# A change to a kernel

A Trainium2 kernel in raw Bass. Each change is traced through the code before it is run; then its result is given, and at the end why.

## The inputs

From the reference program:

~~~python
D_MODEL = 1024
BATCH = 1
SEQ = 256
DEPTH = 2
M_HEADS = 4
M_QK_DIM = 128
M_V_DIM = 256
M_QK_WIDTH = M_HEADS * M_QK_DIM
M_V_WIDTH = M_HEADS * M_V_DIM
M_CHUNK = 64
CONV_K = 4
A_Q_HEADS = 16
A_KV_HEADS = 4
A_HEAD_DIM = 64
A_GROUP = A_Q_HEADS // A_KV_HEADS
A_Q_WIDTH = A_Q_HEADS * A_HEAD_DIM
A_KV_WIDTH = A_KV_HEADS * A_HEAD_DIM
WINDOW = 128
N_BUCKETS = 32
MAX_DISTANCE = 128
D_FF = 4 * D_MODEL
EPS = 1e-6
IN_SIZES = (2 * M_QK_WIDTH, M_V_WIDTH, M_V_WIDTH, M_HEADS, M_HEADS,
            A_Q_WIDTH, A_KV_WIDTH, A_KV_WIDTH, D_MODEL, D_MODEL)
N_IN = sum(IN_SIZES)
DEPTH_2 = 1
HEAD_DIM = 64
N_HEADS_MOBA = 8
N_HEADS_SB = 8
W_MOBA = N_HEADS_MOBA * HEAD_DIM
W_SB = N_HEADS_SB * HEAD_DIM
MOBA_BLOCK = 256
MOBA_TOPK = 3
Q_CHUNK = 128
PEER_HEADS = 8
PEER_NKEYS = 128
PEER_N_EXPERTS = PEER_NKEYS * PEER_NKEYS
PEER_QDIM = 256
PEER_HALF = PEER_QDIM // 2
PEER_TOPK = 16
PEER_TOK_CHUNK = 128
RMS_EPS = 1e-6
IN_WIDTH = sum(IN_SPLITS)
_drawn_inputs = setup_inputs
def setup_inputs(seed=0):
    out = dict(first_inputs(seed))
    for name, value in second_inputs(seed + 1).items():
        if name != "x":
            out[name + "_2"] = value
    return out
def setup_inputs(seed=0):
    import zlib
    import numpy as np
    out = dict(_drawn_inputs(seed))
    spreads = {}
    factors = {'conv_b': 3.53,
     'b_igate': 64.0,
     'attn_sinks': 3.911,
     'norm1_g_2': 3.935,
     'norm2_g_2': 17.102,
     'final_norm_g_2': 27.971}
    for name, (base, spread) in spreads.items():
        noise = np.random.default_rng([zlib.crc32(name.encode()), seed]).standard_normal(out[name].shape)
        drawn = base * np.exp(spread * noise) if base else spread * noise
        out[name] = __import__('jax').numpy.asarray(drawn.astype(out[name].dtype))
    for name, factor in factors.items():
        out[name] = (out[name] * factor).astype(out[name].dtype)
    return out
~~~

## The kernel

This version passes the check below. Parts that the changes do not touch are left out, as marked.

~~~python
from contextlib import ExitStack, contextmanager
import numpy as np
import concourse.bass as bass
from concourse import mybir
F32 = mybir.dt.float32
F32R = mybir.dt.float32r
U32 = mybir.dt.uint32
I32 = mybir.dt.int32
ALU = mybir.AluOpType
ACT = mybir.ActivationFunctionType
X = mybir.AxisListType.X
P = 128
D, SEQ, DEPTH = 1024, 256, 2
TT = SEQ // P
KT = D // P
# ... lines 16 to 19 left out
A_HEADS, A_KV, A_DH = 16, 4, 64
GROUP = A_HEADS // A_KV
# ... lines 22 to 28 left out
P_HEADS, P_KEYS, P_TOP = 8, 128, 16
HP = 2 * P_HEADS
SLOTS = P_HEADS * P_TOP
# ... lines 32 to 40 left out
def route_after(g):
    first = {1: 3, 2: 11}.get(g, P_TOP * (g - 2) + 4)
# ... lines 43 to 50 left out
SIGNALS = {
# ... lines 52 to 66 left out
    "s_ready": "weighted", "num_done": "times the values", "num_ready": "and in memory", "num_ssq": "its sum of squares",
    "den_part": "a step of the denominators", "den_abs": "max(|den|, exp(-m))", "den_rec": "one over it",
    "num_norm": "a step of the heads' norm", "num_factor": "the factor of a head's numerators",
    "mo_sig": "the output gate", "hm_ready": "a head's output",
# ... lines 71 to 76 stand in the diff
    "ff_turned": "the first of the MLP's middle, transposed, in PSUM", "ff_sq": "squares of the MLP's middle", "ff_hi": "their rounded part",
    "ff_lo": "and the rest", "mlp_added": "a part of the MLP is on the residual stream",
    "g_loaded": "a norm's weights are here", "x_fin": "the first block's output",
    "dist": "a step of the distances", "alibi": "a head's slope times distance", "moba_bias": "without the future",
# ... lines 81 to 112 left out
PARAM_ROWS = [("conv_w", 64), ("conv_b", 16)]
N_PARAMS = sum(rows for _, rows in PARAM_ROWS)
def in_columns(of):
    rows = [np.asarray(of[name]).reshape(-1, P) for name, _ in PARAM_ROWS] + [np.asarray(of["mlstm_norm_g"]).reshape(-1, P)]
# ... lines 117 to 138 left out
        elif name in t_in:
# ... lines 140 to 142 left out
        elif name in f_of:
# ... lines 144 to 157 left out
        elif name in t_in:
# ... lines 159 to 187 left out
NU = len(layer_units())
NU, NU2 = len(layer_units()), len(second_units())
# ... lines 190 to 199 left out
    def mark(self, name, key=0, by=1):
        assert (name, self.scope, key) not in self.where, (name, key)
        self.total[name] = self.total.get(name, 0) + by
        self.where[name, self.scope, key] = self.total[name]
        return by
    def at(self, name, key=0, scope=None):
        return self.known.where[name, self.scope if scope is None else scope, key] if self.known else 1
# ... lines 207 to 211 left out
    def unit(self, u):
        return DEPTH * NU + u if self.scope == "second" else self.scope * NU + u
def build(nc, A, out, known):
    counts = Counts(known)
    ctx = ExitStack()
    at, mark = counts.at, counts.mark
    S = {name: ctx.enter_context(nc.semaphore(name)) for name in SIGNALS}
    with ctx:
# ... lines 220 to 224 left out
        xa_hi, xa_lo = sb("xa_hi", [P, KT, SEQ], F32R), sb("xa_lo", [P, KT, SEQ], F32R)
# ... lines 226 to 232 left out
        columns = sb("columns", [P, N_COLUMNS])
# ... lines 234 to 244 left out
        def view(name, at, size):
            assert at + size <= ARENA, (name, at + size)
            used[name] = (at, size)
            return arena[:, at:at + size]
        raw = [view(f"raw{s}", s * UNIT, UNIT) for s in range(RAW_RING)]
        o = RAW_RING * UNIT
        bias = view("bias", o, 16 * 256).rearrange("p (h c) -> p h c", h=A_HEADS)
# ... lines 252 to 258 stand in the diff
        gates = view("gates", o, 8 * SEQ)[0:M_HEADS, :].rearrange("p (r t) -> p r t", r=8)
        o += TT * M_HEADS * VW
        CW = SEQ + CONV_K - 1
        mqk = view("mqk", o, KT * CW).rearrange("p (k t) -> p k t", k=KT)
        sig = mqk[:, :, 0:SEQ]
        pT = view("pT", o, 3 * 512).rearrange("p (c h k) -> p c h k", c=3, h=GROUP)
        o += KT * CW
        qk = view("qk", o, KT * SEQ).rearrange("p (k t) -> p k t", k=KT)
        lg = view("lg", o, GROUP * 384).rearrange("p (h c) -> p h c", h=GROUP)
        o += KT * SEQ
        mo = view("mo", o, TT * D).rearrange("p (t d) -> p t d", t=TT)
        o += TT * D
        ga = view("ga", o, KT * SEQ).rearrange("p (k t) -> p k t", k=KT)
        zw = view("zw", o, M_HEADS * 384).rearrange("p (h c) -> p h c", h=M_HEADS)
        sq = view("sq", o, 4 * 512).rearrange("p (b c) -> p b c", b=4)
        o += KT * SEQ
        gb = view("gb", o, KT * SEQ).rearrange("p (k t) -> p k t", k=KT)
        sm = view("sm", o, 2 * 384).rearrange("p (b c) -> p b c", b=2)
# ... lines 277 to 283 stand in the diff
        acc = [ctx.enter_context(nc.psum_tensor(f"acc{b}", [P, 512], F32)) for b in range(4)]
        att = [ctx.enter_context(nc.psum_tensor(f"att{b}", [P, 512], F32)) for b in range(4)]
        units, units2 = layer_units(), second_units()
        at_unit = {(n, i): k for k, (n, i, _) in enumerate(units)}
# ... lines 288 to 293 left out
        for name, rows in PARAM_ROWS:
# ... lines 295 to 345 left out
        def unit_dma(sp, u):
            g = counts.unit(u)
            src = A["units2"][u * P:(u + 1) * P, :] if counts.scope == "second" else A["units"][counts.scope, u * P:(u + 1) * P, :]
# ... lines 349 to 351 left out
        def sync_program(sp):
# ... lines 353 to 358 left out
            for l in range(DEPTH):
                counts.scope = l
                for u, unit in enumerate(units):
# ... lines 362 to 369 left out
                    elif unit == ("wo", 0, "T"):
                        sp.wait_ge(S["turned"], at("turned", ("hm", KT - 1)))
                        sp.dma_start(g_mlp, rows_of(A["norm_mlp_g"][l:l + 1, :])).then_inc(S["g_loaded"], mark("g_loaded", "mlp", 16))
                        after = A["norm_mix_g"][l + 1:l + 2, :] if l + 1 < DEPTH else A["norm1_g_2"]
# ... lines 374 to 398 left out
        def split_hi(act, u):
            g = counts.unit(u)
            s = SLOT[g]
            if USER[g] is not None:
                act.wait_ge(S["unit_done"], USER[g] + 1)
            act.wait_ge(S[f"w_loaded{s}"], at(f"w_loaded{s}", u))
            nc.scalar.copy(w_hi[:, s, :], raw[s]).then_inc(S["hi_ready"], 1)
        def split_lo(dve, u):
            s = SLOT[counts.unit(u)]
            dve.wait_ge(S["hi_ready"], counts.unit(u) + 1)
            nc.vector.tensor_tensor(w_lo[:, s, :], raw[s], w_hi[:, s, :].bitcast(F32), ALU.subtract).then_inc(S["lo_ready"], 1)
        def passes(out_, lh, ll, rh, rl, first, last):
# ... lines 411 to 419 stand in the diff
                    m = passes(banks[0][:, n_ * SEQ:(n_ + 1) * SEQ], h[:, k, n_ * P:(n_ + 1) * P],
                               lw[:, k, n_ * P:(n_ + 1) * P], xh[:, k, :], xl[:, k, :], k == 0, k == 7)
            m.then_inc(S["unit_done"], mark("unit_done", key))
        def unit_y(banks, s, xh, xl, key, turned=None):
            h, lw = whi(s, "F"), wlo(s, "F")
            for b in range(2):
                for n_ in range(2):
                    for k in range(4):
                        kk = 4 * b + k
                        if turned and n_ == 0:
                            nc.tensor.wait_ge(S["x_lo"], at("x_lo", (turned, kk | 1)))
                        m = passes(banks[b][:, n_ * SEQ:(n_ + 1) * SEQ], h[:, kk, n_ * P:(n_ + 1) * P],
                                   lw[:, kk, n_ * P:(n_ + 1) * P], xh[:, kk, :], xl[:, kk, :], k == 0, k == 3)
            m.then_inc(S["unit_done"], mark("unit_done", key))
# ... lines 434 to 441 left out
        def half_t(banks, s, xh, xl, t, k0, first, last, ks=range(4)):
# ... lines 443 to 448 left out
        def by_tile(pe, operands, ua, k0, first, last, tag, between=lambda t: None, normed=None):
            for t in range(TT):
                for n_, u in enumerate((ua, ua + 1)):
                    b, s, xh, xl = operands(u, t == 0)
                    if normed:
                        pe.wait_ge(S["x_lo"], at("x_lo", (normed, t, n_)))
                    half_t(b, s, xh, xl, t, k0[n_], first[n_], last[n_], range(3))
                    if n_ == 1:
                        between(t)
                    m = half_t(b, s, xh, xl, t, k0[n_], first[n_], last[n_], range(3, 4))
                    if t == 0:
# ... lines 460 to 467 stand in the diff
        eps_d, eps_v, idle, zero_all, idle_dve = small[:, 240:242], small[:, 242:250], small[:, 251:252], small[:, 252:253], small[:, 253:254]
        junk = hn
        def norm_act(act, tag, t):
# ... lines 471 to 479 left out
            else:
                act.wait_ge(S["emptied_dve"], at("emptied_dve", ("wo" if tag == "mlp" else "mix", 2 + t)))
            nc.scalar.activation(junk[:, t, :], x_res[:, t, :], ACT.Square, scale=D ** -0.5, accum_out=ssq[:, t:t + 1]).then_inc(
# ... lines 483 to 511 left out
        def turn_pe(pe, src, tag, ready, kts=KT):
            for t in range(TT):
                pe.wait_ge(S[ready[t][0]], at(*ready[t]))
                for k in range(kts):
                    m = nc.tensor.transpose(att[k // 2][:, (k % 2) * SEQ + t * P:(k % 2) * SEQ + (t + 1) * P],
                                            src(k, t), ident[:])
                    if t == TT - 1:
                        m.then_inc(S["turned"], mark("turned", (tag, k)))
        def turn_act(act, dst_hi, tag, scale, kts=KT):
            for k in range(kts):
                act.wait_ge(S["turned"], at("turned", (tag, k | 1)))
                ps = att[k // 2][:, (k % 2) * SEQ:(k % 2 + 1) * SEQ]
                nc.scalar.activation(dst_hi[:, k, :], ps, ACT.Copy, scale=scale(k)).then_inc(S["x_hi"], mark("x_hi", (tag, k)))
        def turn_dve(dve, dst_hi, dst_lo, tag, scale, kts=KT):
            for k in range(kts):
                dve.wait_ge(S["x_hi"], at("x_hi", (tag, k | 1)))
                ps = att[k // 2][:, (k % 2) * SEQ:(k % 2 + 1) * SEQ]
                nc.vector.scalar_tensor_tensor(dst_lo[:, k, :], ps, scale(k), dst_hi[:, k, :].bitcast(F32),
                                                   ALU.mult, ALU.subtract).then_inc(S["x_lo"], mark("x_lo", (tag, k)))
# ... lines 531 to 535 left out
        mx, negm, sums, esink, rinv = (small[:, 60 + 8 * i:68 + 8 * i] for i in range(5))
# ... lines 537 to 554 left out
        for i in range(4):
            BEFORE["gb", i], BEFORE["bm", i], BEFORE["ba", i] = [("ga", i)], [("gb", i)], [("bm", i)]
        BEFORE["wo", 0], BEFORE["wo", 2] = [("ba", 0), ("ba", 1)], [("ba", 2), ("ba", 3)]
        BEFORE["up", 0], BEFORE["down", 0] = [("wo", 1)], [("wo", 3), ("up", 1)]
# ... lines 559 to 564 stand in the diff
            def step(u, first_time=True):
                name, i, kind = units[u]
                if first_time:
# ... lines 568 to 574 left out
                xh, xl = (xb_hi, xb_lo) if name in ("bm", "wo", "down") else (xa_hi, xa_lo)
# ... lines 576 to 622 left out
            def scores(j):
                if j == 0:
                    pe.wait_ge(S["num_ready"], at("num_ready", (3, 1)))
                    emptied(pe, "ak", 0)
# ... lines 627 to 665 stand in the diff
            if l == 0:
                tile_pe(pe, "mix", 0)
            for u, (name, i, kind) in enumerate(units):
# ... lines 669 to 674 left out
                    by_tile(pe, step, u, (0, 4), (True, False), (False, True), "wo", lambda t: tile_pe(pe, "mlp", 0) if t == 1 else None)
                elif (name, i) == ("up", 0):
                    by_tile(pe, step, u, (0, 4), (True, False), (False, True), "up", lambda t: tile_pe(pe, "mlp", 1) if t == 0 else None, "mlp")
                elif (name, i) == ("down", 14):
                    by_tile(pe, step, u, (4, 4), (False, False), (True, True), "down",
# ... lines 680 to 693 stand in the diff
                    gate_columns()
                elif (name, i) == ("aq", 1):
                    kq(0)
# ... lines 697 to 701 left out
                    num_product(1)
                    kq(3)
                elif (name, i) == ("av", 0):
# ... lines 705 to 735 stand in the diff
            def unit(name, i):
                act.wait_ge(S["unit_done"], at("unit_done", ("u", at_unit[name, i])))
            def gate_split():
                act.wait_ge(S["gate_loaded"], at("gate_loaded"))
                nc.scalar.copy(gate_hi, gate_raw[:]).then_inc(S["gate_hi"], mark("gate_hi"))
            def gate_softplus():
                act.wait_ge(S["gate_nabs"], at("gate_nabs"))
                nc.scalar.activation(g_e, g_n, ACT.Exp).then_inc(S["gate_exp"], mark("gate_exp"))
                act.wait_ge(S["gate_exp"], at("gate_exp"))
                nc.scalar.activation(g_e, g_e, ACT.Ln, bias=1.0).then_inc(S["gate_ln"], mark("gate_ln"))
            def gate_enm():
                act.wait_ge(S["gate_m"], at("gate_m"))
                nc.scalar.activation(g_m, g_m, ACT.Exp).then_inc(S["gate_enm"], mark("gate_enm"))
# ... lines 749 to 753 left out
            def decay_exp():
                act.wait_ge(S["z_masked"], at("z_masked", 1))
                nc.scalar.activation(zw, zw, ACT.Exp).then_inc(S["w_ready"], mark("w_ready"))
            def num_take(h):
                for t in range(TT):
                    act.wait_ge(S["num_done"], at("num_done", (h, t)))
                    nc.scalar.copy(num[:, t, h, :], att[t][:, 0:VW]).then_inc(S["num_ready"], mark("num_ready", (h, t)))
# ... lines 761 to 768 left out
            def probs(j):
                for t in range(TT):
                    act.wait_ge(S["negm_ready"], at("negm_ready", (j, t)))
                    for g in range(GROUP):
                        piece = lg[:, g, 0:P] if t == 0 else lg[:, g, P:3 * P]
# ... lines 774 to 781 stand in the diff
                for c in range(3):
# ... lines 783 to 788 stand in the diff
            def take(name, i):
                b = BANKS[name, i]
                if name == "mqk":
                    unit(name, i)
                    nc.scalar.copy(mqk[:, 2 * i:2 * i + 2, CONV_K - 1:CW], b[0][:].rearrange("p (n t) -> p n t", n=2)).then_inc(
                        S["emptied_act"], mark("emptied_act", (name, i)))
                elif name == "aq":
                    unit(name, i)
                    nc.scalar.mul(aq[:, 2 * i:2 * i + 2, :], b[0][:].rearrange("p (n t) -> p n t", n=2), A_DH ** -0.5).then_inc(
                        S["emptied_act"], mark("emptied_act", (name, i)))
                elif name == "av":
                    unit(name, i)
                    nc.scalar.copy(av, b[0][:].rearrange("p (t v) -> p t v", t=TT)).then_inc(
# ... lines 802 to 810 left out
                elif name == "up":
                    k0 = 4 * (i // 2 % 2) + 2 * (i % 2)
                    if i < 2:
                        act.wait_ge(S["ff_turned"], at("ff_turned", i))
                    else:
                        act.wait_ge(S["emptied_dve"], at("emptied_dve", (name, i)))
# ... lines 817 to 819 left out
                    if i >= 4:
                        act.wait_ge(S["unit_done"], at("unit_done", ("u", at_unit["down", 2 * (i // 2 - 2) + 1])))
                    nc.scalar.copy(xb_hi[:, k0:k0 + 2, :], sq[:, 2 + i % 2, :].rearrange("p (n t) -> p n t", n=2)).then_inc(
# ... lines 823 to 827 left out
            split_hi(act, 2)
            norm_act(act, "mix", 1)
            tile_act(act, xa_hi, "mix", 1)
# ... lines 831 to 843 stand in the diff
                    gate_softplus()
                elif (name, i) == ("mv", 3):
                    gate_enm()
# ... lines 847 to 853 left out
                    num_take(1)
                elif (name, i) == ("av", 0):
                    num_take(2)
# ... lines 857 to 885 stand in the diff
                    tile_act(act, xa_hi, "mlp", 0)
                    split_hi(act, at_unit["up", 2])
                    norm_act(act, "mlp", 1)
# ... lines 889 to 891 left out
        def mlp_add(dve, layer, half, t):
            with counts.within(layer):
                if t == 0:
                    dve.wait_ge(S["tile_done"], at("tile_done", ("down", half)))
                else:
                    dve.wait_ge(S["unit_done"], counts.unit(at_unit["down", 14 + half]) + 1)
                piece = x_res[:, t, 512 * half:512 * half + 512]
                nc.vector.tensor_tensor(piece, BANKS["down", 14 + half][t][:], piece, ALU.add).then_inc(
                    S["mlp_added"], mark("mlp_added", (half, t)))
        def layer_dve(dve, l):
            def unit(name, i):
                dve.wait_ge(S["unit_done"], at("unit_done", ("u", at_unit[name, i])))
# ... lines 904 to 935 left out
                dve.wait_ge(S["emptied_act"], at("emptied_act", ("mqk", tiles[-1] // 2)))
# ... lines 937 to 973 left out
            def hm():
# ... lines 975 to 979 left out
                for t in range(TT):
                    for h in range(M_HEADS):
                        piece = mo[:, t, h * M_DV:(h + 1) * M_DV]
                        nc.vector.scalar_tensor_tensor(piece, num[:, t, h, 0:M_DV], n_c[:, 4 * t + h:4 * t + h + 1], piece,
                                                           ALU.mult, ALU.mult).then_inc(S["hm_ready"], mark("hm_ready", (t, h)))
            def logits(j):
                dve.wait_ge(S["scores_done"], at("scores_done", j))
                if j >= 1:
                    dve.wait_ge(S["probs_turned"], at("probs_turned", (j - 1, 2)))
                if j == 0 and l == 0:
                    dve.wait_ge(S["bias_loaded"], at("bias_loaded"))
                    dve.wait_ge(S["consts"], at("consts", "sink", "start"))
                nc.vector.memset(idle_dve, 0.0)
                sink = neg_sink[:, l, GROUP * j:GROUP * (j + 1)]
                for t in range(TT):
# ... lines 995 to 1036 stand in the diff
                        nc.vector.tensor_copy(mo[:, t, 512 * (i // 2):512 * (i // 2 + 1)], b[t][:]).then_inc(
                            S["emptied_dve"], mark("emptied_dve", (name, i - 1 + t)))
                elif name in ("ga", "gb"):
                    unit(name, i)
                    tile = ga if name == "ga" else gb
                    nc.vector.tensor_copy(tile[:, 2 * i:2 * i + 2, :], b[0][:].rearrange("p (n t) -> p n t", n=2)).then_inc(
                        S["emptied_dve"], mark("emptied_dve", (name, i)))
                elif name in ("bm", "ba"):
                    tile = ga if name == "bm" else gb
                    piece = tile[:, 2 * i:2 * i + 2, :]
                    dve.wait_ge(S["g_sig"], at("g_sig", 0 if name == "bm" else 1))
                    unit(name, i)
                    nc.vector.tensor_tensor(piece, b[0][:].rearrange("p (n t) -> p n t", n=2), piece, ALU.mult).then_inc(
                        S["emptied_dve"], mark("emptied_dve", (name, i)))
                    if name == "ba":
                        y = ga[:, 2 * i:2 * i + 2, :]
                        dve.wait_ge(S["emptied_dve"], at("emptied_dve", (name, i)))
# ... lines 1054 to 1061 left out
                elif name == "up":
                    k0 = 4 * (i // 2 % 2) + 2 * (i % 2)
# ... lines 1064 to 1075 left out
            def ff_rest(i):
                k0 = 4 * (i // 2 % 2) + 2 * (i % 2)
# ... lines 1078 to 1081 left out
            def wo_add(half, t):
                piece = x_res[:, t, 512 * half:512 * (half + 1)]
                nc.vector.tensor_tensor(piece, BANKS["wo", 2 * half][t][:], piece, ALU.add).then_inc(
# ... lines 1085 to 1096 left out
            if l > 0:
                mlp_add(dve, l - 1, 1, 1)
            split_lo(dve, 1)
            norm_dve(dve, "mix", 1, g_next)
# ... lines 1101 to 1112 stand in the diff
                    conv((0, 1))
                elif (name, i) == ("mqk", 2):
                    conv((2, 3))
                elif (name, i) == ("mqk", 3):
# ... lines 1117 to 1125 left out
                    s_take(0)
                    s_take(1)
                elif (name, i) == ("aq", 3):
                    s_take(2)
# ... lines 1130 to 1161 stand in the diff
                    dve.wait_ge(S["g_loaded"], at("g_loaded", "mlp"))
                    norm_dve(dve, "mlp", 0, g_mlp)
                    tile_dve(dve, xa_hi, xa_lo, "mlp", 0)
                    unit(name, i)
# ... lines 1166 to 1170 left out
        def layer_pool(pool, l):
# ... lines 1172 to 1192 left out
            nc.gpsimd.tensor_tensor(n_ms, n_ms, n_ss, ALU.mult).then_inc(S["num_norm"], mark("num_norm", 1))
            pool.wait_ge(S["num_norm"], at("num_norm", 1))
            nc.gpsimd.tensor_tensor(n_ms, n_ms, eps_v, ALU.add).then_inc(S["num_norm"], mark("num_norm", 2))
# ... lines 1196 to 1199 left out
        def start_pool(pool):
            counts.scope = "start"
            nc.gpsimd.memset(ident[:], 0.0).then_inc(S["consts"], mark("consts", "zero"))
            nc.gpsimd.memset(minus_half[:], -0.5)
            nc.gpsimd.memset(eps_d, EPS).then_inc(S["consts"], mark("consts", "eps_d"))
            nc.gpsimd.memset(zero_all, 0.0).then_inc(S["consts"], mark("consts", "zero_all"))
            nc.gpsimd.memset(idle, 0.0).then_inc(S["consts"], mark("consts", "idle"))
            nc.gpsimd.memset(eps_v, M_DV * EPS).then_inc(S["consts"], mark("consts", "eps_v"))
            pool.wait_ge(S["consts"], at("consts", "eps_v"))
            nc.gpsimd.affine_select(out=ident[:], in_=ident[:], compare_op=ALU.not_equal, fill=1.0, base=0,
# ... lines 1210 to 1216 stand in the diff
        def start_pe(pe):
            counts.scope = "start"
            pe.wait_ge(S["consts"], at("consts", "ident"))
        def start_act(act):
# ... lines 1221 to 1248 left out
        FIRST_ATT = 3
        STEPS = [(tag, p) for tag in "ms" for p in range(PAIRS)]
        mx2, negm2, sums2, rinv2 = (small[:, 100 + 4 * i:104 + 4 * i] for i in range(4))
        def pair_at(u):
            n_, odd = divmod(u - FIRST_ATT, 2)
# ... lines 1254 to 1256 left out
        def second_pe(pe):
            def operands(u, first_time=True):
# ... lines 1259 to 1265 left out
                xh, xl = (xb_hi, xb_lo) if name in ("yab", "pq") else (xa_hi, xa_lo)
                return BANKS[name, i], SLOT[counts.unit(u)], xh, xl
            def scores(tag, p):
                q, k_ = (qa, ka) if tag == "m" else (qb, kb)
                emptied2(pe, "ka" if tag == "m" else "kb", p // 2)
                for e in range(2):
                    rows = slice(64 * e, 64 * e + 64)
                    nc.tensor.matmul(att[e][:, 0:P], q[rows, p, 0:P], k_[rows, p, 0:P], start=True, stop=True)
                    m = nc.tensor.matmul(att[e][:, P:3 * P], q[rows, p, P:2 * P], k_[rows, p, :], start=True, stop=True)
                m.then_inc(S["pair_scores"], mark("pair_scores", (tag, p)))
            def turned(tag, p):
# ... lines 1277 to 1283 left out
            def product(tag, p):
# ... lines 1285 to 1287 left out
                for e in range(2):
                    h = 2 * p + e
                    v0, v1 = v[:, 0, h * DH2:(h + 1) * DH2], v[:, 1, h * DH2:(h + 1) * DH2]
# ... lines 1291 to 1347 left out
            def other_queries(h):
                b, s, xh, xl = operands(at_unit2["pq", h])
                unit_f(b, s, xh, xl, ("u", at_unit2["pq", h]))
            def row_times_coefficient(n):
                t = n // SLOTS
                first, last = n % SLOTS == 0, n % SLOTS == SLOTS - 1
# ... lines 1354 to 1365 left out
            for u, (name, i, kind) in enumerate(units2):
# ... lines 1367 to 1375 left out
                else:
                    b, s, xh, xl = operands(u)
# ... lines 1378 to 1406 left out
        def second_act(act):
            def unit(name, i):
                act.wait_ge(S["unit_done"], at("unit_done", ("u", at_unit2[name, i])))
            def weights(tag, p):
                if tag == "m":
                    act.wait_ge(S["pair_negm"], at("pair_negm", p))
                    for e in range(2):
                        for t in range(TT):
                            piece = lg2[:, e, 0:P] if t == 0 else lg2[:, e, P:3 * P]
                            last = (e, t) == (1, 1)
# ... lines 1417 to 1428 left out
            def probs_take(tag, p):
                n_ = STEPS.index((tag, p))
                if n_ >= 1:
                    act.wait_ge(S["pair_done"], at("pair_done", STEPS[n_ - 1]))
                for e in range(2):
                    act.wait_ge(S["pair_turned"], at("pair_turned", (tag, p, e)))
                    nc.scalar.copy(pT2[:, e, :, :], att[2 + e][:, 0:384].rearrange("p (c k) -> p c k", c=3)).then_inc(
                        S["pair_pT"], mark("pair_pT", (tag, p, e)))
# ... lines 1437 to 1470 left out
            def take(name, i):
# ... lines 1472 to 1478 left out
                elif name in ("ka", "kb"):
                    unit(name, i)
                    k_ = ka if name == "ka" else kb
# ... lines 1482 to 1566 left out
        def second_dve(dve):
            def unit(name, i):
                dve.wait_ge(S["unit_done"], at("unit_done", ("u", at_unit2[name, i])))
            def logits(p):
                dve.wait_ge(S["pair_scores"], at("pair_scores", ("m", p)))
                dve.wait_ge(S["moba_bias"], at("moba_bias", 1))
                if p >= 1:
                    dve.wait_ge(S["pair_turned"], at("pair_turned", ("m", p - 1, 1)))
                for e in range(2):
                    for t, (c0, c1) in enumerate(((0, P), (P, 3 * P))):
                        nc.vector.tensor_tensor_reduce(out=lg2[:, e, c0:c1], in0=att[e][:, c0:c1], in1=moba_bias[:, 2 * p + e, c0:c1],
                                                       scale=1.0, scalar=LOWEST, op0=ALU.add, op1=ALU.max,
                                                       accum_out=mx2[:, 2 * t + e:2 * t + e + 1]).then_inc(
                            S["pair_mx"], mark("pair_mx", (p, e, t)))
                dve.wait_ge(S["pair_mx"], at("pair_mx", (p, 1, 1)))
                nc.vector.tensor_scalar(negm2, mx2, -1.0, None, ALU.mult).then_inc(S["pair_negm"], mark("pair_negm", p))
# ... lines 1583 to 1593 left out
            def weights(tag, p):
# ... lines 1595 to 1598 left out
            def y_take(tag, p):
# ... lines 1600 to 1605 left out
                for t in range(TT):
                    dst = y[:, t, P * p:P * (p + 1)].rearrange("p (e d) -> p e d", e=2)
                    src = att[2 + t][:, 3 * P:4 * P].rearrange("p (e d) -> p e d", e=2)
# ... lines 1609 to 1656 left out
            def route(g, part):
                t, h = g // P_HEADS, g % P_HEADS
                halves = [(rank[t][:, 2 * h + i, :], top_s[:, i, :], top_i[:, i, :], i) for i in range(2)]
                sums = [(cand.rearrange("p a b -> p (a b)"), best[:, g, :], pos, 2)]
# ... lines 1661 to 1731 left out
            def last_tile():
                for n_ in range(2):
                    half = slice(512 * n_, 512 * n_ + 512)
# ... lines 1735 to 1740 left out
                for n_ in range(2):
                    half = slice(512 * n_, 512 * n_ + 512)
# ... lines 1743 to 1912 left out
def kernel(**inputs):
# ... lines 1914 to 1923 left out
    for _ in range(2):
        nc = bacc.Bacc("TRN2", target_bir_lowering=False, num_devices=1)
        A = {n[3:]: nc.dram_tensor(n, a.shape, F32, kind="ExternalInput").ap() for n, a in arrays.items()}
# ... lines 1927 to 1930 left out
~~~

## The check

Each version is built for the chip and then run in the instruction-level simulator with its race detector on. The run must end, and the outputs must be finite and agree with the reference within bounds. A version can fail by a data race, a semaphore race, a deadlock, NaN or inf, wrong values, a read of memory that it has not written, or a refusal by the build. The simulator fills memory that was never written with NaN and refuses most reads of bytes that still belong to an earlier tile. The race detector takes semaphore waits and drains, with what follows from them, as order. Queue order serves between TensorE's matmuls and transposes, except in the row-tile case below; on another engine it does not order a compute instruction's write after an earlier compute instruction's read, whatever the distance. It also counts as data races, when nothing orders them, two engines on one PSUM bank and 32-partition quadrant, reads included; two matmuls from different row tiles of one tiling mode into one bank and quadrant; and two Pool instructions in which different Q7 cores both read or both write the same 16 partitions, the cores being counted from each operand's start partition. A wait on an engine's compute instruction covers its earlier compute instructions. Most reads of SBUF or PSUM bytes last written under another tensor's name are refused, padding included.

## Change 1, to the kernel above

~~~diff
--- before.py
+++ after.py
@@ -71,6 +71,7 @@
     "ak_part": "keys of a head are in place", "scores_done": "queries times keys", "mx_ready": "with their bias, and the largest",
     "negm_ready": "minus the maximum", "sink_diff": "the sink's exponent", "sink_exp": "its exp",
     "probs_ready": "exp of the logits, with sums", "denom": "the sum with the sink", "rinv_ready": "one over it",
+    "probs_scaled": "a tile's weights times that", "even_scored": "the even heads' scores of the first tile",
     "probs_turned": "the weights are transposed, in PSUM", "pT_ready": "and in memory", "pv_done": "times the values",
     "ha_ready": "a tile of the output",
     "g_sig": "a branch's gate", "y_ready": "the sum of the branches", "y_hi": "its rounded part", "y_lo": "and the rest",
@@ -252,7 +253,7 @@
         o += 16 * 256
         VW = M_DV + 1
         mv = view("mv", o, TT * M_HEADS * VW).rearrange("p (t h v) -> p t h v", t=TT, h=M_HEADS)
-        ha = view("ha", o, TT * D).rearrange("p (t d) -> p t d", t=TT)
+        ha = view("ha", o, KT * SEQ).rearrange("p (k t) -> p k t", k=KT)
         o += TT * M_HEADS * VW
         num = view("num", o, TT * M_HEADS * VW).rearrange("p (t h v) -> p t h v", t=TT, h=M_HEADS)
         hn = view("hn", o, TT * D).rearrange("p (t d) -> p t d", t=TT)
@@ -277,7 +278,7 @@
         o += KT * SEQ
         aq = view("aq", o, KT * SEQ).rearrange("p (k t) -> p k t", k=KT)
         o += KT * SEQ
-        ak = view("ak", o, 2 * A_KV * SEQ).rearrange("p (e j t) -> p e j t", e=2, j=A_KV)
+        ak = view("ak", o, 2 * A_KV * SEQ)[:, 0:A_KV * SEQ].rearrange("p (j t) -> p j t", j=A_KV)
         o += 2 * A_KV * SEQ
         av = view("av", o, TT * 256).rearrange("p (t v) -> p t v", t=TT)
         o += TT * 256
@@ -411,9 +412,11 @@
             nc.tensor.matmul(out_, lh, rh, start=first, stop=False)
             nc.tensor.matmul(out_, ll, rh, start=False, stop=False)
             return nc.tensor.matmul(out_, lh, rl, start=False, stop=last)
-        def unit_f(banks, s, xh, xl, key, turned=None):
+        def unit_f(banks, s, xh, xl, key, turned=None, between=lambda: None):
             h, lw = whi(s, "F"), wlo(s, "F")
             for n_ in range(2):
+                if n_ == 1:
+                    between()
                 for k in range(8):
                     if turned and n_ == 0:
                         nc.tensor.wait_ge(S["x_lo"], at("x_lo", (turned, k | 1)))
@@ -460,8 +463,10 @@
                         m.then_inc(S["tile_done"], mark("tile_done", (tag, n_)))
                     else:
                         m.then_inc(S["unit_done"], mark("unit_done", ("u", u)))
-        def unit_t(banks, s, xh, xl, k0, first, last, key):
+        def unit_t(banks, s, xh, xl, k0, first, last, key, between=lambda: None):
             for t in range(TT):
+                if t == 1:
+                    between()
                 m = half_t(banks, s, xh, xl, t, k0, first, last)
             m.then_inc(S["unit_done"], mark("unit_done", key))
         ssq, rstd = small[:, 0:2], small[:, 2:4]
@@ -559,6 +564,10 @@
         for i in range(4, 16):
             BEFORE["up", i] = [("up", i - 2)]
         BY_ACT = {"mqk", "mv", "aq", "av"}
+        SCORED_AFTER = {("mo", 1): 0, ("mo", 3): 1, ("ga", 1): 2, ("ga", 3): 3}
+        TURNED_WITHIN = {("mo", 3): 0, ("ga", 1): 1, ("ga", 3): 2, ("gb", 1): 3}
+        SCORED_UNITS = {at_unit[after]: j for after, j in SCORED_AFTER.items()}
+        SPLIT_EARLY = {at_unit[after] + 3 for after in SCORED_AFTER}
         def emptied(eng, name, i):
             eng.wait_ge(S["emptied_act" if name in BY_ACT else "emptied_dve"], at("emptied_act" if name in BY_ACT else "emptied_dve", (name, i)))
         def layer_pe(pe, l):
@@ -627,39 +636,39 @@
                     emptied(pe, "aq", 3)
                 else:
                     pe.wait_ge(S["pT_ready"], at("pT_ready", (j - 1, 2)))
-                for g in range(GROUP):
-                    h = GROUP * j + g
-                    q, k_ = aq[:, h // 2, :], ak[:, h % 2, j, :]
-                    nc.tensor.matmul(att[0][:, g * P:(g + 1) * P], q[:, 0:P], k_[:, 0:P], start=True, stop=True)
-                    m = nc.tensor.matmul(att[1 + g // 2][:, (g % 2) * SEQ:(g % 2 + 1) * SEQ], q[:, P:2 * P], k_[:, :],
-                                         start=True, stop=True)
+                for g, t in ((0, 0), (1, 1), (2, 0), (3, 1), (0, 1), (1, 0), (2, 1), (3, 0)):
+                    if (g, t) == (1, 0):
+                        pe.wait_ge(S["even_scored"], at("even_scored", j))
+                    rows = slice(A_DH * (g % 2), A_DH * (g % 2) + A_DH)
+                    q, k_ = aq[rows, (GROUP * j + g) // 2, :], ak[rows, j, :]
+                    if t == 0:
+                        m = nc.tensor.matmul(att[2][:, g * P:(g + 1) * P], q[:, 0:P], k_[:, 0:P], start=True, stop=True)
+                    else:
+                        nc.tensor.matmul(att[g % 2][:, (g // 2) * SEQ:(g // 2 + 1) * SEQ], q[:, P:2 * P], k_[:, :], start=True, stop=True)
+                    if (g, t) == (2, 0):
+                        m.then_inc(S["even_scored"], mark("even_scored", j))
                 m.then_inc(S["scores_done"], mark("scores_done", j))
             def turn_probs(j):
-                pe.wait_ge(S["probs_ready"], at("probs_ready", (j, 7)))
                 for c in range(3):
+                    if c < 2:
+                        pe.wait_ge(S["probs_scaled"], at("probs_scaled", (j, c)))
                     for g in range(GROUP):
                         m = nc.tensor.transpose(att[c][:, g * P:(g + 1) * P], lg[:, g, c * P:(c + 1) * P], ident[:])
                     m.then_inc(S["probs_turned"], mark("probs_turned", (j, c)))
             def pv(j):
                 pe.wait_ge(S["pT_ready"], at("pT_ready", (j, 2)))
                 if j >= 1:
-                    pe.wait_ge(S["ha_ready"], at("ha_ready", (j - 1, 1)))
+                    pe.wait_ge(S["ha_ready"], at("ha_ready", j - 1))
                 else:
                     emptied(pe, "av", 0)
-                v0, v1 = av[:, 0, j * A_DH:(j + 1) * A_DH], av[:, 1, j * A_DH:(j + 1) * A_DH]
-                for g in range(GROUP):
-                    nc.tensor.matmul(att[3][:, g * A_DH:(g + 1) * A_DH], pT[:, 0, g, :], v0, start=True, stop=True)
-                for g in range(GROUP):
-                    c = 256 + g * A_DH
-                    nc.tensor.matmul(att[3][:, c:c + A_DH], pT[:, 1, g, :], v0, start=True, stop=False)
-                    m = nc.tensor.matmul(att[3][:, c:c + A_DH], pT[:, 2, g, :], v1, start=False, stop=True)
+                for c, (t, tv) in enumerate(((0, 0), (1, 0), (1, 1))):
+                    for e in range(2):
+                        m = nc.tensor.matmul(att[3][A_DH * e:A_DH * e + A_DH, t * SEQ:(t + 1) * SEQ], av[:, tv, j * A_DH:(j + 1) * A_DH],
+                                             pT[:, c, e::2, :], start=c < 2, stop=c != 1)
                 m.then_inc(S["pv_done"], mark("pv_done", j))
             def turn_hm():
-                pe.wait_ge(S["ha_ready"], at("ha_ready", (3, 1)))
+                pe.wait_ge(S["ha_ready"], at("ha_ready", A_KV - 1))
                 turn_pe(pe, lambda k, t: mo[:, t, k * P:(k + 1) * P], "hm", [("hm_ready", (0, 3)), ("hm_ready", (1, 3))])
-            def turn_ha():
-                pe.wait_ge(S["x_lo"], at("x_lo", ("hm", KT - 1)))
-                turn_pe(pe, lambda k, t: ha[:, t, k * P:(k + 1) * P], "ha", [("ha_ready", (3, 0)), ("ha_ready", (3, 1))])
             def early_tile(later):
                 with counts.within(later):
                     tile_pe(pe, "mix", 0)
@@ -680,14 +689,20 @@
                             lambda t: early_tile(l + 1) if t == 1 and l + 1 < DEPTH else None)
                 else:
                     b, s, xh, xl = step(u)
+                    j = TURNED_WITHIN.get((name, i))
+                    between = (lambda: None) if j is None else (lambda: turn_probs(j))
                     if kind == "F":
-                        unit_f(b, s, xh, xl, ("u", u), {("bm", 0): "hm", ("ba", 0): "ha"}.get((name, i)))
+                        unit_f(b, s, xh, xl, ("u", u), {("bm", 0): "hm", ("ba", 0): "ha"}.get((name, i)), between)
                     elif kind == "V":
                         unit_v(b, s, xh, xl, ("u", u))
                     elif name == "down":
                         unit_t(b, s, xh, xl, 4 * (i // 2 % 2), i < 2, False, ("u", u))
                     else:
-                        unit_t(b, s, xh, xl, 4 * (i % 2), i % 2 == 0, i % 2 == 1, ("u", u))
+                        unit_t(b, s, xh, xl, 4 * (i % 2), i % 2 == 0, i % 2 == 1, ("u", u), between)
+                if (name, i) in TURNED_WITHIN:
+                    pv(TURNED_WITHIN[name, i])
+                if (name, i) in SCORED_AFTER:
+                    scores(SCORED_AFTER[name, i])
                 if (name, i) == ("mqk", 3):
                     gate_products()
                 elif (name, i) == ("aq", 0):
@@ -705,31 +720,8 @@
                     num_product(2)
                 elif (name, i) == ("mo", 0):
                     num_product(3)
-                elif (name, i) == ("mo", 1):
-                    scores(0)
-                elif (name, i) == ("mo", 2):
-                    turn_probs(0)
-                elif (name, i) == ("mo", 3):
-                    pv(0)
-                    scores(1)
-                elif (name, i) == ("ga", 0):
-                    turn_probs(1)
-                elif (name, i) == ("ga", 1):
-                    pv(1)
-                    scores(2)
-                elif (name, i) == ("ga", 2):
-                    turn_probs(2)
-                elif (name, i) == ("ga", 3):
-                    pv(2)
-                    scores(3)
-                elif (name, i) == ("gb", 0):
-                    turn_probs(3)
-                elif (name, i) == ("gb", 1):
-                    pv(3)
                 elif (name, i) == ("gb", 3):
                     turn_hm()
-                elif (name, i) == ("bm", 0):
-                    turn_ha()
                 elif (name, i) == ("up", 2):
                     turn_up()
         def layer_act(act, l):
@@ -774,8 +766,9 @@
                         nc.scalar.activation(piece, piece, ACT.Exp, bias=negm[:, 4 * t + g:4 * t + g + 1],
                                              accum_out=sums[:, 4 * t + g:4 * t + g + 1]).then_inc(
                             S["probs_ready"], mark("probs_ready", (j, GROUP * t + g)))
-                act.wait_ge(S["sink_diff"], at("sink_diff", (j, 1)))
-                nc.scalar.activation(esink, esink, ACT.Exp).then_inc(S["sink_exp"], mark("sink_exp", j))
+                    act.wait_ge(S["sink_diff"], at("sink_diff", (j, t)))
+                    e = esink[:, 4 * t:4 * t + 4]
+                    nc.scalar.activation(e, e, ACT.Exp).then_inc(S["sink_exp"], mark("sink_exp", (j, t)))
             def probs_take(j):
                 if j >= 1:
                     act.wait_ge(S["pv_done"], at("pv_done", j - 1))
@@ -783,6 +776,11 @@
                     act.wait_ge(S["probs_turned"], at("probs_turned", (j, c)))
                     nc.scalar.copy(pT[:, c, :, :], att[c][:].rearrange("p (h k) -> p h k", h=GROUP)).then_inc(
                         S["pT_ready"], mark("pT_ready", (j, c)))
+            def ha_rounded():
+                act.wait_ge(S["ha_ready"], at("ha_ready", A_KV - 1))
+                unit("gb", 3)
+                for k in range(0, KT, 2):
+                    nc.scalar.copy(xa_hi[:, k:k + 2, :], ha[:, k:k + 2, :]).then_inc(S["x_hi"], mark("x_hi", ("ha", k + 1)))
             def sigmoid(tile, name, sem_, key):
                 act.wait_ge(S["emptied_dve"], at("emptied_dve", (name, 3)))
                 nc.scalar.activation(tile, tile, ACT.Sigmoid).then_inc(S[sem_], mark(sem_, key))
@@ -831,13 +829,18 @@
             if l == 0:
                 act.wait_ge(S["params_loaded"], at("params_loaded", 0, "start"))
             for u, (name, i, kind) in enumerate(units):
-                if 0 < u < NU - 2 and (name, i) not in (("wo", 3), ("up", 0)):
+                if 0 < u < NU - 2 and (name, i) not in (("wo", 3), ("up", 0)) and u + 2 not in SPLIT_EARLY:
                     split_hi(act, u + 2)
+                if (name, i) in TURNED_WITHIN:
+                    probs_take(TURNED_WITHIN[name, i])
                 if (name, i) == ("up", 2):
                     take("up", 0)
                     take("up", 1)
                 if (name, i) not in (("up", 0), ("up", 1)):
                     take(name, i)
+                if (name, i) in SCORED_AFTER:
+                    split_hi(act, u + 3)
+                    probs(SCORED_AFTER[name, i])
                 if (name, i) == ("mqk", 0):
                     gate_split()
                 elif (name, i) == ("mv", 2):
@@ -857,29 +860,14 @@
                 elif (name, i) == ("mo", 0):
                     num_take(3)
                     num_squares()
-                elif (name, i) == ("mo", 1):
-                    probs(0)
-                elif (name, i) == ("mo", 2):
-                    probs_take(0)
-                elif (name, i) == ("mo", 3):
-                    probs(1)
-                elif (name, i) == ("ga", 0):
-                    probs_take(1)
-                elif (name, i) == ("ga", 1):
-                    probs(2)
-                elif (name, i) == ("ga", 2):
-                    probs_take(2)
-                elif (name, i) == ("ga", 3):
-                    probs(3)
-                elif (name, i) == ("gb", 0):
-                    probs_take(3)
+                elif (name, i) == ("gb", 1):
                     sigmoid(mo, "mo", "mo_sig", 0)
                     sigmoid(ga, "ga", "g_sig", 0)
                 elif (name, i) == ("gb", 3):
                     turn_act(act, xb_hi, "hm", lambda k: m_col(l, k))
                     sigmoid(gb, "gb", "g_sig", 1)
                 elif (name, i) == ("bm", 0):
-                    turn_act(act, xa_hi, "ha", lambda k: 1.0)
+                    ha_rounded()
                 elif (name, i) == ("wo", 3):
                     norm_act(act, "mlp", 0)
                     split_hi(act, at_unit["up", 1])
@@ -995,42 +983,51 @@
                     for g in range(GROUP):
                         h = GROUP * j + g
                         if t == 0:
-                            dst, b, src = lg[:, g, 0:P], bias[:, h, P:2 * P], att[0][:, g * P:(g + 1) * P]
+                            dst, b, src = lg[:, g, 0:P], bias[:, h, P:2 * P], att[2][:, g * P:(g + 1) * P]
                         else:
                             dst, b = lg[:, g, P:3 * P], bias[:, h, :]
-                            src = att[1 + g // 2][:, (g % 2) * SEQ:(g % 2 + 1) * SEQ]
+                            src = att[g % 2][:, (g // 2) * SEQ:(g // 2 + 1) * SEQ]
                         nc.vector.tensor_tensor_reduce(out=dst, in0=src, in1=b, scale=1.0, scalar=LOWEST, op0=ALU.add,
                                                        op1=ALU.max, accum_out=mx[:, 4 * t + g:4 * t + g + 1]).then_inc(
                             S["mx_ready"], mark("mx_ready", (j, t, g)))
                     dve.wait_ge(S["mx_ready"], at("mx_ready", (j, t, GROUP - 1)))
                     nc.vector.scalar_tensor_tensor(negm[:, 4 * t:4 * t + 4], mx[:, 4 * t:4 * t + 4], -1.0, sink,
                                                    ALU.mult, ALU.min).then_inc(S["negm_ready"], mark("negm_ready", (j, t)))
-                for t in range(TT):
                     dve.wait_ge(S["negm_ready"], at("negm_ready", (j, t)))
                     nc.vector.tensor_tensor(esink[:, 4 * t:4 * t + 4], negm[:, 4 * t:4 * t + 4], sink, ALU.subtract).then_inc(
                         S["sink_diff"], mark("sink_diff", (j, t)))
-            def denominators(j):
-                dve.wait_ge(S["sink_exp"], at("sink_exp", j))
-                nc.vector.tensor_tensor(rinv, sums, esink, ALU.add).then_inc(S["denom"], mark("denom", j))
-                dve.wait_ge(S["denom"], at("denom", j))
-                nc.vector.reciprocal(rinv, rinv).then_inc(S["rinv_ready"], mark("rinv_ready", j))
+            def normalise(j):
+                for t in range(TT):
+                    r = rinv[:, 4 * t:4 * t + 4]
+                    dve.wait_ge(S["sink_exp"], at("sink_exp", (j, t)))
+                    nc.vector.tensor_tensor(r, sums[:, 4 * t:4 * t + 4], esink[:, 4 * t:4 * t + 4], ALU.add).then_inc(
+                        S["denom"], mark("denom", (j, t)))
+                    dve.wait_ge(S["denom"], at("denom", (j, t)))
+                    nc.vector.reciprocal(r, r).then_inc(S["rinv_ready"], mark("rinv_ready", (j, t)))
+                    dve.wait_ge(S["rinv_ready"], at("rinv_ready", (j, t)))
+                    p, width = (lg[:, :, 0:P], P) if t == 0 else (lg[:, :, P:3 * P], 2 * P)
+                    nc.vector.tensor_tensor(p, p, r.unsqueeze(2).broadcast_to([P, GROUP, width]), ALU.mult).then_inc(
+                        S["probs_scaled"], mark("probs_scaled", (j, t)))
             def ha_take(j):
                 dve.wait_ge(S["pv_done"], at("pv_done", j))
-                dve.wait_ge(S["rinv_ready"], at("rinv_ready", j))
-                for t in range(TT):
-                    nc.vector.tensor_tensor(ha[:, t, j * 256:(j + 1) * 256].rearrange("p (h d) -> p h d", h=GROUP),
-                                                att[3][:, t * 256:(t + 1) * 256].rearrange("p (h d) -> p h d", h=GROUP),
-                                                rinv[:, 4 * t:4 * t + 4].unsqueeze(2).broadcast_to([P, GROUP, A_DH]), ALU.mult).then_inc(
-                        S["ha_ready"], mark("ha_ready", (j, t)))
+                nc.vector.tensor_copy(ha[:, 2 * j:2 * j + 2, :].rearrange("p g (t n) -> p t g n", t=TT),
+                                      att[3][:].rearrange("p (t g n) -> p t g n", t=TT, g=2)).then_inc(
+                    S["ha_ready"], mark("ha_ready", j))
+            def ha_rest():
+                for k in range(0, KT, 2):
+                    dve.wait_ge(S["x_hi"], at("x_hi", ("ha", k + 1)))
+                    nc.vector.tensor_tensor(xa_lo[:, k:k + 2, :], ha[:, k:k + 2, :], xa_hi[:, k:k + 2, :].bitcast(F32),
+                                            ALU.subtract).then_inc(S["x_lo"], mark("x_lo", ("ha", k + 1)))
             def take(name, i):
                 b = BANKS[name, i]
                 if name == "ak":
                     unit(name, i)
-                    for j in range(A_KV):
-                        ps = b[0][64 * (j % 2):64 * (j % 2) + 64, (j // 2) * SEQ:(j // 2 + 1) * SEQ]
+                    for odd in range(2):
+                        ps = b[0][64 * odd:64 * odd + 64, :].rearrange("p (j t) -> p j t", j=2)
                         for half in range(2):
-                            nc.vector.tensor_copy(ak[64 * half:64 * half + 64, half, j, :], ps).then_inc(
-                                S["emptied_dve" if (j, half) == (3, 1) else "ak_part"], mark("emptied_dve" if (j, half) == (3, 1) else "ak_part", (name, i) if (j, half) == (3, 1) else (j, half)))
+                            last = (odd, half) == (1, 1)
+                            nc.vector.tensor_copy(ak[64 * half:64 * half + 64, odd::2, :], ps).then_inc(
+                                S["emptied_dve" if last else "ak_part"], mark("emptied_dve" if last else "ak_part", (name, i) if last else (odd, half)))
                 elif name == "mo" and i % 2 == 1:
                     unit(name, i)
                     for t in range(TT):
@@ -1101,12 +1098,19 @@
             tile_dve(dve, xa_hi, xa_lo, "mix", 1)
             split_lo(dve, 2)
             for u, (name, i, kind) in enumerate(units):
-                if 0 < u < NU - 2 and (name, i) not in (("wo", 3), ("up", 0)):
+                if u - 1 in SCORED_UNITS:
+                    normalise(SCORED_UNITS[u - 1])
+                if 0 < u < NU - 2 and (name, i) not in (("wo", 3), ("up", 0)) and u + 2 not in SPLIT_EARLY:
                     split_lo(dve, u + 2)
                 if (name, i) == ("up", 2):
                     ff_rest(0)
                     ff_rest(1)
                 take(name, i)
+                if (name, i) in TURNED_WITHIN:
+                    ha_take(TURNED_WITHIN[name, i])
+                if (name, i) in SCORED_AFTER:
+                    logits(SCORED_AFTER[name, i])
+                    split_lo(dve, u + 3)
                 if (name, i) == ("mqk", 0):
                     gate_split()
                 elif (name, i) == ("mqk", 1):
@@ -1130,32 +1134,13 @@
                 elif (name, i) == ("ak", 0):
                     s_take(3)
                 elif (name, i) == ("mo", 1):
-                    logits(0)
                     num_scale()
-                elif (name, i) == ("mo", 2):
-                    denominators(0)
-                elif (name, i) == ("mo", 3):
-                    ha_take(0)
-                    logits(1)
-                elif (name, i) == ("ga", 0):
-                    denominators(1)
-                elif (name, i) == ("ga", 1):
-                    ha_take(1)
-                    logits(2)
-                elif (name, i) == ("ga", 2):
-                    denominators(2)
-                elif (name, i) == ("ga", 3):
-                    ha_take(2)
-                    logits(3)
-                elif (name, i) == ("gb", 0):
-                    denominators(3)
                 elif (name, i) == ("gb", 1):
-                    ha_take(3)
                     hm()
                 elif (name, i) == ("gb", 3):
                     turn_dve(dve, xb_hi, xb_lo, "hm", lambda k: m_col(l, k))
                 elif (name, i) == ("bm", 0):
-                    turn_dve(dve, xa_hi, xa_lo, "ha", lambda k: 1.0)
+                    ha_rest()
                 elif (name, i) == ("wo", 3):
                     dve.wait_ge(S["tile_done"], at("tile_done", ("wo", 1)))
                     wo_add(1, 0)
@@ -1210,7 +1195,6 @@
                                         pattern=[[-1, P]], channel_multiplier=1).then_inc(S["consts"], mark("consts", "ident"))
             nc.gpsimd.memset(scan_in[:, 0:1], 1.0).then_inc(S["consts"], mark("consts", "ones"))
             nc.gpsimd.memset(scan_in[:, 1:2], 0.0).then_inc(S["consts"], mark("consts", "zeros"))
-            nc.gpsimd.memset(ak, 0.0).then_inc(S["consts"], mark("consts", "ak"))
             pool.wait_ge(S["params_loaded"], at("params_loaded", 0))
             nc.gpsimd.tensor_scalar(neg_sink, neg_sink, -1.0, None, ALU.mult).then_inc(
                 S["consts"], mark("consts", "sink"))
~~~

### Trace

**Step 1. Inventory, in diff order.**
- Signals: adds `probs_scaled`, `even_scored`.
- `ha` becomes [P, 8, 256], features on partitions. `ak` becomes [P, 4, 256] in the first half of its old view.
- `unit_f` and `unit_t` take a `between` callback, run after their first half.
- Tables `SCORED_AFTER`, `TURNED_WITHIN`, `SPLIT_EARLY`.
- PE: `scores` uses 64-row operands into att[0..2]; `turn_probs` waits on `probs_scaled`; `pv` writes transposed heads into att[3]; `turn_ha` goes.
- ACT: sink exp per tile; `ha_rounded` writes xa_hi; calls reordered; sigmoids of mo and ga move to gb 1.
- DVE: `logits` sources change; `normalise` scales lg; `ha_take` is one copy; `ha_rest` writes xa_lo; `ak` in four copies.
- Pool: `memset(ak)` goes.

**Step 2. Layout of keys and queries.** Head h = 4j+g has its query at `aq[rows, (GROUP*j+g)//2]`, rows 64·(g%2), matching the take of two heads per k. The key copy reads `b[0][64*odd:...]`, column blocks 0 and 1, which are heads odd and odd+2, into `ak[64*half.., odd::2, :]`. Both halves hold all four heads: every row that a K=64 product reads is written, so the removed zero fill loses nothing there. `emptied_dve` sits on copy (1,1), last of the four. Whether an omitted line still asks for `("consts","ak")` cannot be seen.

**Step 3. Do row tiles collide in `scores`?** Order: (0,0) even→att[2]; (1,1) odd→att[1]; (2,0) even→att[2], increments `even_scored`; (3,1) odd→att[1]; (0,1) even→att[0]; the wait; (1,0) odd→att[2]; (2,1) even→att[0]; (3,0) odd→att[2]. att[0] sees only row tile 0, att[1] only row tile 64. In att[2] the change of tile comes after `pe.wait_ge(S["even_scored"], ...)`, whose increment is on the second even product and covers the first. `m` is last set by (3,0), so `scores_done` is on the final matmul. Each product is its own start/stop group on its own columns; by the Trainium skill a first matmul clears bits, not data, so neighbours survive.

**Step 4. Earlier users of these banks.** For j ≥ 1 the wait on `pT_ready (j-1, 2)` covers ACT's reads of att[0], att[1], att[2]. For j = 0 the waits on `num_ready (3,1)` and `emptied` stand. DVE reads t = 0 from att[2] and t = 1 from `att[g % 2]`, columns (g//2)·256, as written. `turn_probs(j)` overwrites att[0] after `probs_scaled (j,0)`; that DVE instruction follows every read in `logits(j)`, t = 1 included, so the wait covers them.

**Step 5. Softmax chain.** `turn_probs` dropped its `probs_ready` wait. Is lg final? `normalise` waits for `sink_exp (j,t)`, issued on ACT after the four exps of tile t, covering lg and sums. The transposes of c = 0 need tile 0; c = 1 and c = 2 need tile 1, awaited at c = 1. On reuse, `normalise(j+1)` writes rinv after `sink_exp (j+1,0)`, which ACT issues after `sink_diff (j+1,0)`, a DVE instruction later than the old read of rinv: ordered by semaphores. negm and esink at j+1 come after `sink_exp (j,t)` was awaited. lg is rewritten after `probs_turned (j,2)`. ACT's sums at j+1 follow `negm_ready (j+1,0)`, later than DVE's read.

**Step 6. `pv`.** Output [64, 256] at partitions 64e; stationary av [128, 64]; moving `pT[:, c, e::2, :]`, 2×128 = 256 columns. c = 0 writes columns 0–255; c = 1 starts columns 256–511; c = 2 adds. The start at c = 1 clears bits only after group c = 0 is complete, and e picks separate quadrants. K is 128 throughout, so one row tile. Pairs (0,0), (1,0), (1,1) match lg's pieces. Feature 256j+128g'+64e+d lands at k = 2j+g', partition 64e+d, which `ha_take` copies with equal [P,2,2,128] shapes. The moving operand has two free dims against one in the output, equal in count; no printed line shows a rule against that. att[3] reuse waits on `ha_ready (j-1)`.

**Step 7. Rounded `ha`.** The old wait on `x_lo ("hm",7)` guarded att before `turn_ha`. Later writers come after bm 0, whose first half waits for `x_lo` at 1, 3, 5, 7 of hm. `ha_rounded` writes xa_hi after `unit("gb", 3)`, the last xa reader; `ha_rest` writes xa_lo after `x_hi`. ba 0 asks `("ha", k | 1)`: 1, 3, 5, 7, exactly the marked keys. ha needs 2048 columns where mv has 2056, and pv(0) follows every read of mv on PE. Another omitted use of `("turned", ("ha", ...))` cannot be ruled out.

**Step 8. Can the new order hang?** With U = mo 1: ACT and DVE split U+2 at the top and U+3 at the end, then skip U+3 at U+1, so `hi_ready` and `lo_ready` still climb in unit order. With three slots U+3 waits for U, with two for U+1, which needs neither probs nor turn. In mo 3, PE stops mid-unit for `probs_scaled (0,1)`: DVE emits it at the top of mo 2, after ACT's `probs(0)` at the end of mo 1. ACT's `probs_take(0)` waits for `probs_turned`, so it does not wait on the unit that is held. DVE's `take(mo,3)` then `ha_take(0)` follow PE's order, and ga 1 repeats it. The last trip: `normalise(3)` at gb 0, turn within gb 1, `ha_take(3)`, then `hm`, which needs sigmoids issued after `probs_take(3)`. No cycle appears.

**Step 9. Is the callback ever skipped?** mo goes through `unit_t`, ga and gb through `unit_f`; the accumulation groups are closed before `between`, or lie in acc banks that the transposes do not touch. `j` is bound and used in the same iteration.

**Step 10. Weighing.** No fault found on printed lines. The riskiest new access is the odd-row product into att[2], closed by the `even_scored` wait. What remains is unseen lines that could name a removed mark, and the shape of `pT[:, c, e::2, :]`. The forecast is a pass.

Verdict before the run: it passes the check (chance of passing: 82 in 100).

### Result

The version passed the check. It also gave the right result on a Trainium2 chip.

## Why change 1 passed

A near version failed with a data race:

~~~text
PsumBankConflict: PSUM bank conflict (core 0): PE WRITE(att2) and the earlier PE WRITE(att2) both use PSUM bank 6, partitions 0-31, and nothing orders them: the earlier instruction is PE instruction #693 and engine PE is only synchronized with PE instructions through #668. PSUM collision: two Tensor Engine matmuls from different row tiles (stationary operands at SBUF partitions 0 and 64, tiling mode 64x128) write the same PSUM bank quadrant (partitions 0-127 and 0-127) without ordering. The PE array runs different row tiles of one tiling mode concurrently; on trn2 this is NRT error 1004 (PSUM_COLLISION) at 4 or more fp32 columns per matmul and silently wrong sums at 1-2 columns.
[cut]
~~~

From that version to this one:

~~~diff
--- before.py
+++ after.py
@@ -72,5 +72,5 @@
     "negm_ready": "minus the maximum", "sink_diff": "the sink's exponent", "sink_exp": "its exp",
     "probs_ready": "exp of the logits, with sums", "denom": "the sum with the sink", "rinv_ready": "one over it",
-    "probs_scaled": "a tile's weights times that",
+    "probs_scaled": "a tile's weights times that", "even_scored": "the even heads' scores of the first tile",
     "probs_turned": "the weights are transposed, in PSUM", "pT_ready": "and in memory", "pv_done": "times the values",
     "ha_ready": "a tile of the output",
@@ -637,5 +637,7 @@
                 else:
                     pe.wait_ge(S["pT_ready"], at("pT_ready", (j - 1, 2)))
-                for g, t in ((0, 0), (1, 1), (0, 1), (1, 0), (2, 1), (3, 0), (3, 1), (2, 0)):
+                for g, t in ((0, 0), (1, 1), (2, 0), (3, 1), (0, 1), (1, 0), (2, 1), (3, 0)):
+                    if (g, t) == (1, 0):
+                        pe.wait_ge(S["even_scored"], at("even_scored", j))
                     rows = slice(A_DH * (g % 2), A_DH * (g % 2) + A_DH)
                     q, k_ = aq[rows, (GROUP * j + g) // 2, :], ak[rows, j, :]
@@ -644,4 +646,6 @@
                     else:
                         nc.tensor.matmul(att[g % 2][:, (g // 2) * SEQ:(g // 2 + 1) * SEQ], q[:, P:2 * P], k_[:, :], start=True, stop=True)
+                    if (g, t) == (2, 0):
+                        m.then_inc(S["even_scored"], mark("even_scored", j))
                 m.then_inc(S["scores_done"], mark("scores_done", j))
             def turn_probs(j):
~~~

The change splits each score product to 64 rows, so even heads run on row tile 0 and odd heads on row tile 64, and the first tile of queries of all four heads shares `att[2]`. This is where it could most easily break.

The deciding rule comes from the message and the PSUM page: matmuls of different row tiles of one tiling mode may run concurrently, and queue order does not keep them apart in one bank and quadrant.

In this version (0,0) and (2,0) write `att[2]` first, (2,0) carries `m.then_inc(S["even_scored"], ...)`, and `pe.wait_ge(S["even_scored"], at("even_scored", j))` precedes (1,0), the first odd product there. (3,0) follows it. `att[0]` and `att[1]` each get one row tile through `att[g % 2]`.

The near version had the order (0,0), (1,1), (0,1), (1,0) and no `even_scored`. Its message names two unordered writes of `att2`, from stationary operands at partitions 0 and 64, with PE synchronized only through #668 while the earlier write is #693. The first such pair in that order is likely (0,0) against (1,0).

The kernel before the change used full-height operands over a zero-filled `ak`, so its score products had no differing row tiles.

The trace in hindsight. Step 3 decided it: it walked all eight products, gave `att[0]` and `att[1]` one row tile each, and closed `att[2]` with the `even_scored` wait. 

The pass settles the doubts of steps 2 and 7 about omitted lines naming `("consts","ak")` or `("turned", ("ha", ...))`, and step 6's about the operand `pT[:, c, e::2, :]`.

Step 8 rested on a guess of two or three slots, the ring size being left out. It tested only the split of U+3; the split of u+2 at the top of mo 3, issued ahead of `probs_take(0)`, was not examined. The run shows no hang there.

To carry over. When matmuls are cut to part of the rows, list for each PSUM bank which row tiles write it; where two of them of one tiling mode share a bank and quadrant, look for a semaphore wait or an explicit drain between the last product of one and the first of the other, since queue order does not serve.
